# A change to a kernel

A Trainium2 kernel in raw Bass. Each change is traced through the code before it is run; then its result is given, and at the end why.

## The inputs

From the reference program:

~~~python
D_MODEL = 1024
BATCH = 1
SEQ = 512
DEPTH = 2
DEC_BATCH = 8
DEC_SEQ = 4
PAST_LEN = 512
PAGE_SIZE = 128
N_EVEN = (DEPTH + 1) // 2
N_ODD = DEPTH // 2
SSM_HEADS = 16
SSM_HEAD_DIM = 64
D_SSM = SSM_HEADS * SSM_HEAD_DIM
SSM_GROUPS = 2
D_STATE = 128
SSD_CONV = 4
SSD_CHUNK = 128
CONV_DIM = D_SSM + 2 * SSM_GROUPS * D_STATE
ATT_HEADS = 16
ATT_HEAD_DIM = 64
D_ATT = ATT_HEADS * ATT_HEAD_DIM
Q_BLOCK = 128
SB_SCALE = ATT_HEAD_DIM ** -0.5
SB_BIAS_INIT = -6.0
_S0 = D_SSM
_S1 = _S0 + CONV_DIM
_S2 = _S1 + SSM_HEADS
_S3 = _S2 + D_ATT
_S4 = _S3 + D_ATT
SPLIT_EVEN = (_S0, _S1, _S2, _S3, _S4)
IN_EVEN = _S4 + D_ATT
D_SC = D_MODEL
SC_WIDTH = 3
N_EXPERT_GROUPS = 4
EXPERTS_PER_GROUP = 8
N_EXPERTS = N_EXPERT_GROUPS * EXPERTS_PER_GROUP
TOP_K = 2
D_EXPERT = 256
RMS_EPS = 1e-6
kernel_name = "hybrid_ssd_stickbreak_shortconv_hmoe_step"
~~~

The reference program's inputs, by name, type and shape:

~~~text
x_prompt: float32 [1, 512, 1024]
x_sample: float32 [8, 4, 1024]
c_prompt: float32 [1, 1024]
c_sample: float32 [8, 1024]
state_ssm: float32 [1, 8, 16, 64, 128]
state_ssd_conv: float32 [1, 8, 3, 1536]
cache_k: float32 [1, 40, 128, 16, 64]
cache_v: float32 [1, 40, 128, 16, 64]
page_table: int32 [8, 4]
state_short_conv: float32 [1, 8, 2, 1024]
ada_w: float32 [2, 1024, 6144]
ada_b: float32 [2, 6144]
ln_mix_g: float32 [2, 1024]
ln_ffn_g: float32 [2, 1024]
mix_w_in: float32 [1, 1024, 5648]
mix_w_out: float32 [1, 2048, 1024]
ssd_conv_w: float32 [1, 4, 1536]
ssd_conv_b: float32 [1, 1536]
ssd_dt_bias: float32 [1, 16]
ssd_a_log: float32 [1, 16]
ssd_d: float32 [1, 16]
ssd_norm_g: float32 [1, 1024]
sb_bias: float32 [1, 16]
sc_w_in: float32 [1, 1024, 3072]
sc_conv_w: float32 [1, 3, 1024]
sc_w_out: float32 [1, 1024, 1024]
moe_w_group: float32 [2, 1024, 4]
moe_b_group: float32 [2, 4]
moe_w_router: float32 [2, 1024, 32]
moe_b_router: float32 [2, 32]
moe_w_gate: float32 [2, 32, 1024, 256]
moe_w_up: float32 [2, 32, 1024, 256]
moe_w_down: float32 [2, 32, 256, 1024]
final_g: float32 [1024]
~~~

## The kernel

This version passes the check below. Parts that the changes do not touch are left out, as marked.

~~~python
from contextlib import ExitStack
import concourse.bass as bass
from concourse import mybir
F32 = mybir.dt.float32
F32R = mybir.dt.float32r
I32 = mybir.dt.int32
ALU = mybir.AluOpType
ACT = mybir.ActivationFunctionType
AX_X = mybir.AxisListType.X
P = 128
D = 1024
KT = D // P
TP = 512
NB, NQ = 8, 4
TS = NB * NQ
# ... lines 16 to 20 left out
H, HD = 16, 64
# ... lines 22 to 26 left out
CAP = 64
OVB = -(-((2 * T - 1) // CAP) // 4) * 4
NBLK = NE + OVB
# ... lines 30 to 36 stand in the diff
                  ("d_skip", 8), ("norm_g", 8), ("sc_w", 24), ("dt_bias", 16), ("a_log", 16), ("sb_bias", 16),
                  ("router_b", 72), ("sb_rows", 1), ("before", NQ), ("own_head", 8)):
    COLS[_name] = (_at, _at + _n)
    _at += _n
N_SMALL = _at
class Chain:
    def __init__(self, eng, sem):
        self.eng, self.sem, self.n = eng, sem, 0
    def did(self, ins):
        ins.then_inc(self.sem, 1)
        self.n += 1
        return ins
    def settle(self):
        if self.n:
            self.eng.wait_ge(self.sem, self.n)
    def step(self, ins):
        self.did(ins)
        self.settle()
class Trunk:
    def __init__(self, nc, ctx, io):
        self.nc, self.ctx, self.io = nc, ctx, io
        self.phase_sems = []
        self.offset = {}
        sb = self.sb
        self.xT = sb("xT", [P, KT, T])
        self.hT = sb("hT", [P, KT, T])
        self.mod = sb("mod", [P, 96, NC9])
        self.small = sb("small", [P, N_SMALL])
        self.ident = sb("ident", [P, P])
        self.ones = sb("ones", [P, P])
        self.neg_ones = sb("neg_ones", [P, P])
        self.neg_tri = sb("neg_tri", [P, P])
        self.tri_le = sb("tri_le", [P, P])
# ... lines 70 to 82 left out
    def sb(self, name, shape, dt=F32, ctx=None):
        self.offset[name] = -(-self.nc.sbuf_base // 32) * 32
        return (ctx or self.ctx).enter_context(self.nc.sbuf_tensor(name, shape, dt))
# ... lines 86 to 103 left out
def phase_constants(k, ada):
    nc, io = k.nc, k.io
    cT = k.cT
    loaded, made, cond_ready = k.sem("loaded"), k.sem("made"), k.sem("cond_ready")
    cond_loaded, padded = k.sem("cond_loaded"), k.sem("padded")
    with nc.Block() as block:
# ... lines 110 to 130 left out
        def _(pool):
# ... lines 132 to 141 left out
            def keep(m, pattern, base, mult, op, fill):
                own.did(nc.gpsimd.affine_select(out=m, in_=m, pattern=pattern, base=base, channel_multiplier=mult,
                                                compare_op=op, fill=fill))
# ... lines 145 to 173 left out
    def __init__(self, k, name, kt, w, ctx, held_at=None):
# ... lines 175 to 187 left out
        self.first, self.ahead = w.rearrange("(k p) n -> p k n", p=P), False
# ... lines 189 to 203 left out
        self.w_z, self.first = (w.rearrange("(k p) n -> p k n", p=P) for w in (w_z, w_x))
# ... lines 205 to 207 left out
        self.ready, self.upper, self.lower, self.used, self.kept = (
            k.sem("zp_" + n) for n in ("ready", "upper", "lower", "used", "kept"))
# ... lines 210 to 259 left out
class Begun:
# ... lines 261 to 263 left out
    def products(self, pe, slots, x_hi, x_lo, low, count):
# ... lines 265 to 268 left out
        for j in range(KT):
            pe.wait_ge(low, count(j))
            for t in range(2):
                f = slice(t * P, (t + 1) * P)
                for h in range(2):
                    cols = slice(h * HALF, (h + 1) * HALF)
                    for n, (w, x) in enumerate(((slots.hi[0], x_hi), (slots.hi[0], x_lo), (slots.lo[0], x_hi))):
                        last = nc.tensor.matmul(self.ps[0][t][:, h, 0:HALF], w[:, j, f], x[:, j, cols],
                                                start=(j == 0 and n == 0), stop=(j == KT - 1 and n == 2),
                                                skip_group_check=True)
                if j == KT - 1:
                    last.then_inc(k.mm_done[0][t], 1)
def phase_project(k, name, kt, parts, slots=None, next_w=None, begun=None):
    nc = k.nc
    base = k.rounds
# ... lines 284 to 386 left out
def copies_to(nc, dst, first=0, pad=0):
# ... lines 388 to 391 left out
class AdaWeights:
    COLS = 2048
    def __init__(self, k, name, parts, slots, ctx, at=None):
# ... lines 395 to 402 left out
        self.used, self.copied, self.turned, self.out, self.folded = (
            k.sem(f"{name}_{n}") for n in ("used", "copied", "turned", "out", "folded"))
# ... lines 405 to 441 left out
def phase_start(k, ada, h_hi, slots, begun):
# ... lines 443 to 446 left out
    with ExitStack() as ctx:
# ... lines 448 to 452 left out
        with nc.Block() as block:
# ... lines 454 to 480 left out
            def _(act):
                nc.scalar.preload_act_table_set("sqrt_and_others")
                for j in range(KT):
                    dst = sq[:, j - 1, :] if j else k.acc[:, :]
# ... lines 485 to 492 left out
                for j in range(KT):
                    act.wait_ge(s["scaled"], j + 1)
                    nc.scalar.activation(h_hi[:, j, 0:TP], k.hT[:, j, 0:TP], ACT.Identity,
                                         bias=k.mod[:, shift0 + j, 0:1]).then_inc(s["high"], 1)
# ... lines 497 to 502 left out
            def _(dve):
# ... lines 504 to 521 left out
                def scale(j):
# ... lines 523 to 576 left out
def phase_attention_prompt(k, vtok, mixT, qn, kn, ada):
# ... lines 578 to 593 left out
    with ExitStack() as ctx:
# ... lines 595 to 605 left out
        def ring(tile, step, e, cols=None):
# ... lines 607 to 609 left out
        def beside(tile, step, e, cols=None):
# ... lines 611 to 615 left out
        with nc.Block() as block:
# ... lines 617 to 761 left out
            def _(pool):
                def mask(d, done):
                    nc.gpsimd.affine_select(out=d, in_=d, pattern=[[1, P]], base=0, channel_multiplier=-1,
                                            compare_op=ALU.is_gt, fill=0.0).then_inc(done, 1)
# ... lines 766 to 776 left out
def phase_attention_sample(k, mixT, qn, kn, zs, h_hi, held):
# ... lines 778 to 791 left out
    with ExitStack() as ctx:
# ... lines 793 to 813 left out
        bias = k.col("sb_rows", 0)
        def groups():
            return [(slice(32 * (2 * bb + o), 32 * (2 * bb + o) + 32), bb, 4 * o) for bb in range(2) for o in range(2)]
        with nc.Block() as block:
# ... lines 818 to 845 left out
            def _(pe):
# ... lines 847 to 852 left out
                for t in range(ROUNDS):
                    for j in range(4):
                        for r, bb, j0 in groups():
                            last = nc.tensor.matmul(zn_ps[r, t * NQ:(t + 1) * NQ], qz[:, j0 + j, 2 * t + bb, :],
                                                    kn[:, j0 + j, 2 * t + bb, :], start=(j == 0), stop=(j == 3),
                                                    skip_group_check=True)
# ... lines 859 to 876 left out
                def sums(t):
# ... lines 878 to 917 left out
            def _(dve):
# ... lines 919 to 948 left out
                def running(t):
                    own.did(V.tensor_copy(sp_t[:, t % 2, 0:1], sp_n[:, t, 0:1]))
                    dve.wait_ge(s["ln"], t + 1)
                    own.did(V.scalar_tensor_tensor(out=sp_t[:, t % 2, 1:1 + KEYS], in0=z_ps[t % 2][:, :], scalar=bias,
                                                   in1=sp_t[:, t % 2, 1:1 + KEYS], op0=ALU.add, op1=ALU.max))
                    own.settle()
                    own.step(V.tensor_tensor_scan(cum[:, t % 2, :], sp_t[:, t % 2, :], sp_t[:, t % 2, :], 0.0, ALU.add,
                                                  ALU.bypass))
                    if t >= 2:
                        dve.wait_ge(s["tr"], t - 1)
                    V.scalar_tensor_tensor(out=w_t[:, t % 2, :], in0=z_ps[t % 2][:, :], scalar=bias,
                                           in1=cum[:, t % 2, 1:1 + KEYS], op0=ALU.add, op1=ALU.subtract)\
                     .then_inc(s["arg"], 1)
# ... lines 962 to 1037 left out
def phase_ssd_project(k, xc, zs, dt_tok, h_hi, held):
    nc, io = k.nc, k.io
    loaded, kept_done, stored, own_d, mult, conv, sample = (
# ... lines 1041 to 1044 left out
    base = k.rounds
    with ExitStack() as ctx:
# ... lines 1047 to 1060 left out
        def begin(sp):
            sp.dma_start(held.raw[1][:, :, :], held.first[:, :, 256:512]).then_inc(k.w_ready[1], 16)
# ... lines 1063 to 1066 left out
        def there(eng, step):
            for t in range(2):
                eng.wait_ge(k.ps_free[step % 2][t], base + step // 2 + 2)
# ... lines 1070 to 1080 left out
        def conv_vector(dve, step):
# ... lines 1082 to 1090 left out
            nc.vector.tensor_tensor(w_dt_lo[:, :, :], w_dt[:, :, :], w_dt_hi[:, :, :], ALU.subtract).then_inc(split, 1)
# ... lines 1092 to 1097 left out
        def silu(act, step):
            act.wait_ge(conv, 6 * (step + 1))
            for i in (2 * step, 2 * step + 1):
                nc.scalar.activation(xc[:, i, 0:TP], xc[:, i, 0:TP], ACT.Silu, bias=k.col("conv_b", i)).then_inc(act_done, 1)
# ... lines 1102 to 1116 left out
        with nc.Block() as block:
# ... lines 1118 to 1138 left out
            def _(dve):
# ... lines 1140 to 1152 left out
                bias = k.small[:, COLS["dt_bias"][0]:COLS["dt_bias"][1]]
# ... lines 1154 to 1171 left out
                own.step(V.tensor_scalar(w1[:, :, :], w1[:, :, :], 1.0, 1.0e-30, ALU.subtract, ALU.max))
# ... lines 1173 to 1180 left out
            def _(act):
# ... lines 1182 to 1188 left out
                nc.scalar.activation(u[:, :, :], u[:, :, :], ACT.Exp).then_inc(l_done, 1)
# ... lines 1190 to 1192 left out
def phase_ssd(k, xc, hi_late, mixT, dt_tok):
    nc, io = k.nc, k.io
    UNITS = [(0, q) for q in range(4)] + [(1, q) for q in range(4)] + [(4, 0)]
    UNITS += [(2, q) for q in range(4)] + [(3, q) for q in range(4)]
# ... lines 1197 to 1202 stand in the diff
               4: [(2, 0)], 5: [(2, 1), (4, 0)], 6: [(2, 2), (4, 1)], 7: [(2, 3), (4, 2), (4, 3)],
               9: [(3, 0)], 10: [(3, 1)], 11: [(3, 2)], 12: [(3, 3)]}
    SUMS_AT, TURN_SUMS_AT = {9: (0, 1), 10: (2, 3)}, {11: (0, 1), 12: (2, 3)}
# ... lines 1206 to 1208 left out
    for step in range(N):
# ... lines 1210 to 1212 left out
        for t in TURN_SUMS_AT.get(step, ()):
            turn_no["sums", t] = len(turn_no)
    cb_no = {c: i for i, c in enumerate((0, 1, 2, 4, 3))}
    bank_no = {("chunk", 0): 0, ("chunk", 1): 1, ("sums", 0): 2, ("sums", 1): 2, ("sums", 2): 3, ("sums", 3): 3,
# ... lines 1217 to 1225 stand in the diff
    with ExitStack() as ctx:
        x_tok = nc.alloc_sbuf_tensor_at("x_tok", [P, 2, D], F32, offset=k.offset["hold"])
        b_tok = k.sb("b_tok", [P, 2, 2 * NS], ctx=ctx)
        xdt = nc.alloc_sbuf_tensor_at("xdt", [P, 2, D], F32, offset=k.offset["hold"] + 8192)
        x4 = nc.alloc_sbuf_tensor_at("x4", [TS, D], F32, offset=k.offset["hT"])
        xd4 = nc.alloc_sbuf_tensor_at("xd4", [TS, D], F32, offset=k.offset["hT"] + 4096)
        bm = nc.alloc_sbuf_tensor_at("bm", [TS, NB, 2 * NS], F32, offset=k.offset["hT"] + 8192)
        zeros = nc.alloc_sbuf_tensor_at("ss_zeros", [P, 256], F32, offset=k.offset["hT"] + 16384)
        b4 = nc.alloc_sbuf_tensor_at("b4", [TS, 2 * NS], F32, offset=k.offset["qn"])
        dA = k.sb("dA", [P, TT, H], ctx=ctx)
        neg_a = k.sb("neg_a", [P, H], ctx=ctx)
        to_end = k.sb("to_end", [P, TT, H], ctx=ctx)
        cd = k.sb("cd", [P, 4, H], ctx=ctx)
        cds = k.sb("cds", [P, NB, H], ctx=ctx)
# ... lines 1240 to 1246 stand in the diff
        dec = k.sb("dec", [P, 2, 4 * P], ctx=ctx)
# ... lines 1248 to 1253 stand in the diff
        sst = k.sb("sst", [P, NB, D], ctx=ctx)
        ac_ps = k.ps("ss_acps", [P, 512], ctx)
        tr_ps = k.ps("ss_trps", [P, 512], ctx)
        bc_ps = k.ps("ss_bc", [P, 512], ctx)
        seg_ps = k.ps("ss_seg", [P, 512], ctx)
        y_ps = [k.ps(f"ss_y{i}", [P, 512], ctx) for i in range(2)]
        st_ps = [k.ps(f"ss_st{i}", [P, 512], ctx) for i in range(2)]
        def tokens(c):
            return TOK[c]
        def x_of(c):
            return x4[:, :] if c == 4 else x_tok[:, c % 2, :]
        def xdt_of(c):
            return xd4[:, :] if c == 4 else xdt[:, c % 2, :]
        def by_head(ap):
            return ap.rearrange("p (h e) -> p h e", e=HD)
        def dec_of(i):
            return dec[:, i % 2, :].rearrange("p (h t) -> p h t", t=P)
        def e_of(i):
            return e_t[:, i % 3, :].rearrange("p (h t) -> p h t", t=P)
        with nc.Block() as block:
            @block.sync
            def _(sp):
                sp.dma_start(sst[:, :, :], io["ssm_state"]).then_inc(s["sload"], 16)
                sp.wait_ge(s["zeroed"], 1)
# ... lines 1278 to 1289 left out
            def _(pe):
                pe.wait_ge(s["made"], 4)
                pe.wait_ge(s["dA"], 2)
# ... lines 1293 to 1301 stand in the diff
                        pe.wait_ge(s["trc"], turn_no[c, part])
                    g0, g1 = GROUPS[part]
                    for i in range(g0, g1):
                        last = nc.tensor.transpose(tr_ps[0:n, (i - g0) * P:(i - g0 + 1) * P], xc[:, i, a:a + n],
                                                   k.ident[:, :])
# ... lines 1307 to 1313 stand in the diff
                            last = nc.tensor.matmul(ac_ps[0:n, 256 + g * P:256 + g * P + n], xc[:, 8 + g, a:a + n],
                                                    xc[:, 10 + g, a:a + n], start=True, stop=True)
# ... lines 1316 to 1335 stand in the diff
                    pe.wait_ge(s["m"], i + 1)
                    if i >= 2:
                        pe.wait_ge(s["yo"], i - 1)
                    if c == 4:
                        y = y_ps[i % 2][:, 0:KT * TS].rearrange("p (j t) -> p j t", t=TS)
                        for h in range(H):
                            r = slice(64 * (h % 2), 64 * (h % 2) + 64)
                            last = nc.tensor.matmul(y[r, h // 2, :], xd4[:, h * HD:(h + 1) * HD], dec[0:TS, i % 2, h * TS:(h + 1) * TS],
# ... lines 1344 to 1351 stand in the diff
                        r = slice(64 * (h % 2), 64 * (h % 2) + 64)
                        y = y_ps[i % 2][r, (h // 2) * P:(h // 2) * P + P]
                        f = slice((4 * q + h) * HD, (4 * q + h + 1) * HD)
                        last = nc.tensor.matmul(y, xdt[:, c % 2, f], dec_of(i)[:, h, :], start=True, stop=(c == 0),
                                                skip_group_check=True)
                        if c:
                            last = nc.tensor.matmul(y, st[:, (c - 1) % 2, f], e_of(i)[:, h, :], start=False,
                                                    stop=True, skip_group_check=True)
                    last.then_inc(s["y"], 1)
                def state_product(c):
                    pe.wait_ge(s["xw"], cb_no[c] + 1)
                    for g in range(2):
                        if bank_no["chunk", c]:
                            pe.wait_ge(emptied[g], bank_no["chunk", c])
                        nc.tensor.matmul(st_ps[g][:, :], b_tok[:, c % 2, g * NS:(g + 1) * NS],
                                         x_tok[:, c % 2, g * 512:(g + 1) * 512], start=True, stop=True)\
# ... lines 1368 to 1374 stand in the diff
                        for g in range(2):
                            r = slice(32 * (2 * bb + g), 32 * (2 * bb + g) + 32)
                            b = 2 * t + bb
                            last = nc.tensor.matmul(st_ps[t % 2][r, :], e4[:, b, 8 * g:8 * g + 8, :].rearrange("p h q -> p (h q)"),
                                                    sst[:, b, g * 512:(g + 1) * 512], start=True, stop=True,
                                                    skip_group_check=True)
                    last.then_inc(filled[t % 2], 1)
                def turn_sample_sums(t):
                    pe.wait_ge(s["oc"], t + 1)
                    pe.wait_ge(s["trc"], turn_no["sums", t])
                    nc.tensor.transpose(tr_ps[:, 0:P], oc[:, t, :, :].rearrange("p d e -> p (d e)"), k.ident[:, :])\
                      .then_inc(s["tr"], 1)
                def update_product(b):
                    if b == 0:
                        pe.wait_ge(s["bm"], 1)
                        pe.wait_ge(s["xw"], cb_no[4] + 1)
# ... lines 1391 to 1396 left out
                for i in range(FIRST_UPDATE + NB):
                    if i < N:
                        decay_sums(i)
                    if 1 <= i <= N:
# ... lines 1401 to 1408 left out
                    if i < N and UNITS[i][1] == 1:
                        state_product(UNITS[i][0])
# ... lines 1411 to 1413 left out
            def _(dve):
                own = Chain(dve, s["own_d"])
                V = nc.vector
                dve.wait_ge(s["aexp"], 1)
                own.step(V.tensor_scalar(neg_a[:, :], neg_a[:, :], -1.0, None, ALU.mult))
                V.tensor_tensor(dA[:, :, :], dt_tok[:, :, :], neg_a[:, :].unsqueeze(1).to_broadcast([P, TT, H]),
                                ALU.mult).then_inc(s["dA"], 1)
# ... lines 1421 to 1426 stand in the diff
                        dve.wait_ge(s["trc"], turn_no[c, 1] + 1)
                        if 2 <= c < 4:
                            dve.wait_ge(s["y"], POS[c - 2, 3] + 1)
                        V.tensor_tensor(by_head(xdt_of(c)), by_head(x_of(c)),
                                        dt_tok[0:n, c, :].unsqueeze(2).to_broadcast([n, H, HD]), ALU.mult)\
                         .then_inc(s["xdt"], 1)
# ... lines 1433 to 1439 stand in the diff
                        dve.wait_ge(s["cb"], cb_no[c] + 1)
                        if 2 <= c < 4:
                            dve.wait_ge(s["m"], POS[c - 2, 3] + 1)
                        both = ac_ps[0:n, 256:512].rearrange("p (g l) -> p g l", g=2)[:, :, 0:n]
                        below = (k.tri_same if c == 4 else k.tri_le)[:, :].unsqueeze(1).to_broadcast([n, 2, n])
                        V.tensor_tensor(cbs4[:, :, :] if c == 4 else cbs[:, c % 2, :, :], both, below, ALU.mult)\
                         .then_inc(s["cbc"], 1)
                def weigh(i):
                    c, q = UNITS[i]
                    dve.wait_ge(s["decx"], i + 1)
                    dve.wait_ge(s["cbc"], cb_no[c] + 1)
                    if c == 4:
                        d = dec[0:TS, i % 2, :].rearrange("p (g h t) -> p g h t", g=2, t=TS)
                        w = cbs4[:, :, :].unsqueeze(2).to_broadcast([TS, 2, 8, TS])
                    else:
                        d = dec_of(i)
                        w = cbs[:, c % 2, q // 2, :].unsqueeze(1).to_broadcast([P, 4, P])
                    V.tensor_tensor(d, d, w, ALU.mult).then_inc(s["m"], 1)
                def skip(i):
                    c, q = UNITS[i]
                    a, n = tokens(c)
                    dve.wait_ge(s["y"], i + 1)
# ... lines 1462 to 1467 left out
                    for t in range(2):
                        j = 2 * q + t
                        ins = V.scalar_tensor_tensor(out=mixT[:, j, a:a + n], in0=xc[:, j, a:a + n],
                                                     scalar=k.col("d_skip", j), in1=y_ps[i % 2][:, t * P:t * P + n],
                                                     op0=ALU.mult, op1=ALU.add)
                        if t == 0:
                            own.did(ins)
                        else:
                            ins.then_inc(s["yo"], 1)
                def decay_state(c):
# ... lines 1478 to 1481 left out
                    if c >= 2:
                        dve.wait_ge(s["y"], POS[c - 1, 3] + 1)
                    own.step(V.tensor_tensor(by_head(st[:, c % 2, :]), by_head(st[:, (c - 1) % 2, :]),
                                             cd[:, c, :].unsqueeze(2).to_broadcast([P, H, HD]), ALU.mult))
                def add_state(c):
                    for g in range(2):
# ... lines 1488 to 1491 left out
                        else:
                            ins = V.tensor_tensor(st[:, c % 2, f], st[:, c % 2, f], st_ps[g][:, :], ALU.add)
                        ins.then_inc(emptied[g], 1)
                def own_sums(t):
                    dve.wait_ge(filled[t % 2], bank_no["sums", t] + 1)
# ... lines 1497 to 1500 left out
                    dve.wait_ge(emptied[t % 2], bank_no["sums", t] + 1)
# ... lines 1502 to 1504 left out
                def place_sums(t):
                    dve.wait_ge(s["tr"], turn_no["sums", t] + 1)
                    turned = tr_ps[:, 0:P].rearrange("p (b j g q) -> p b j g q", b=2, g=2, q=NQ)
                    for g in range(2):
                        r = slice(64 * g, 64 * g + 64)
                        for bb in range(2):
                            a = TP + NQ * (2 * t + bb)
                            ins = V.tensor_copy(mixT[r, 0:KT, a:a + NQ], turned[r, bb, :, g, :])
                            if g and bb:
                                ins.then_inc(s["trc"], 1)
                            else:
                                own.did(ins)
                def sample_result():
                    own.settle()
                    dve.wait_ge(s["yo"], SAMPLE + 1)
                    dve.wait_ge(s["trc"], turn_no["sums", ROUNDS - 1] + 1)
                    V.tensor_tensor(mixT[:, 0:KT, TP:T], mixT[:, 0:KT, TP:T], skip4[:, :, :], ALU.add)\
                     .then_inc(s["turned"], 1)
# ... lines 1523 to 1530 left out
                for i in range(FIRST_UPDATE + NB):
# ... lines 1532 to 1537 left out
                    if i < N and UNITS[i][1] == 1:
                        decay_state(UNITS[i][0])
                    for t in SUMS_AT.get(i, ()):
                        own_sums(t)
                    if i < N and UNITS[i][1] == 1:
                        add_state(UNITS[i][0])
# ... lines 1544 to 1549 left out
                own.settle()
                dve.wait_ge(s["turned"], 1)
                dve.wait_ge(s["yo"], N)
            @block.scalar
            def _(act):
                nc.scalar.activation(neg_a[:, :], k.small[:, COLS["a_log"][0]:COLS["a_log"][1]], ACT.Exp)\
                  .then_inc(s["aexp"], 1)
                def keep(c, part):
# ... lines 1558 to 1560 left out
                            act.wait_ge(filled[g], bank_no["chunk", c - 2] + 1)
                    g0, g1 = GROUPS[part]
                    act.wait_ge(s["tr"], turn_no[c, part] + 1)
# ... lines 1564 to 1592 stand in the diff
                nc.scalar.activation(cd[:, :, :], ac_ps[:, 80:144].rearrange("p (c h) -> p c h", h=H), ACT.Exp)\
                  .then_inc(s["aexp"], 1)
# ... lines 1595 to 1609 stand in the diff
                act.wait_ge(s["upper"], 4)
            @block.gpsimd
            def _(pool):
                own = Chain(pool, s["own_p"])
                own.step(nc.gpsimd.memset(tri_gt[:, :], 1.0))
                nc.gpsimd.affine_select(out=tri_gt[:, :], in_=tri_gt[:, :], pattern=[[-1, P]], base=0,
# ... lines 1616 to 1626 stand in the diff
                            hh = slice(8 * g, 8 * g + 8)
                            w = xc[:, 10 + g, a:a + n].rearrange("p (b q) -> p b q", q=NQ).unsqueeze(1)
                            ins = nc.gpsimd.tensor_tensor(e4[:, :, hh, :].rearrange("p b h q -> p h b q"), by_row[:, hh, :, :],
                                                          w.to_broadcast([P, 8, NB, NQ]), ALU.mult)
                            if g:
                                ins.then_inc(s["cs"], 1)
                            else:
                                own.did(ins)
                        own.settle()
# ... lines 1636 to 1638 left out
                    nc.gpsimd.tensor_tensor(e, e, w, ALU.mult).then_inc(s["cs"], 1)
                for i in range(N):
                    with_c(i)
                    if i == 4:
                        nc.gpsimd.tensor_tensor(mat4[:, :, :], k.tri_same[:, :].unsqueeze(1).to_broadcast([TS, H, TS]),
                                                dA[0:TS, 4, :].unsqueeze(2).to_broadcast([TS, H, TS]), ALU.mult)\
                          .then_inc(s["mat4"], 1)
# ... lines 1646 to 1649 left out
                    if i == 7:
                        pool.wait_ge(s["trc"], turn_no[4, 2] + 1)
# ... lines 1652 to 1654 left out
                    for b in DECAY_AT.get(i, ()):
                        pool.wait_ge(filled[(b // 2) % 2], bank_no["sums", b // 2] + 1)
# ... lines 1657 to 1659 left out
class GatedHalf:
    def __init__(self, k, zs, mixT, mix_r, hi_gated, xc, slots):
        self.k, self.zs, self.mixT, self.mix_r, self.hi, self.xc, self.slots = k, zs, mixT, mix_r, hi_gated, xc, slots
        (self.gated, self.squared, self.added, self.mean, self.eps, self.root, self.rstd, self.spread, self.scaled,
         self.high, self.low, self.turn_low, self.turn_high, self.w_half, self.hi_half, self.lo_half) = (
            k.sem("gn_" + n) for n in ("gated", "squared", "added", "mean", "eps", "root", "rstd", "spread", "scaled",
# ... lines 1666 to 1685 left out
    def spread_out(self, pe):
# ... lines 1687 to 1693 left out
        last.then_inc(self.spread, 1)
    def first_block(self, pe, ps, x_hi, x_lo, base):
        k, nc = self.k, self.k.nc
        hi, lo = self.slots.hi[0], self.slots.lo[0]
        upper, lower = range(KT, 2 * KT), range(KT)
        def add(t, tiles, w, x, start=False, stop=False):
            f = slice(t * P, (t + 1) * P)
            for h in range(2):
                for j in tiles:
                    last = nc.tensor.matmul(ps[t][:, h, 0:HALF], w[:, j, f], x(j)[:, h * HALF:(h + 1) * HALF],
                                            start=start and j == tiles[0], stop=stop and j == tiles[-1],
                                            skip_group_check=True)
# ... lines 1706 to 1708 left out
        pe.wait_ge(k.ps_free[0][0], base + 1)
        add(0, upper, hi, x_hi, start=True)
        self.statistics(pe)
        pe.wait_ge(k.ps_free[0][1], base + 1)
        add(1, upper, hi, x_hi, start=True)
# ... lines 1714 to 1720 left out
        pe.wait_ge(k.w_hi[0], base + 1)
# ... lines 1722 to 1724 left out
        pe.wait_ge(k.w_lo[0], base + 1)
# ... lines 1726 to 1730 left out
    def vector_part(self, dve, x_hi):
        k, V = self.k, self.k.nc.vector
# ... lines 1733 to 1751 left out
        V.tensor_tensor(lo[0][:, half, :], raw[0][:, half, :], hi[0][:, half, :], ALU.subtract).then_inc(self.lo_half, 1)
# ... lines 1753 to 1766 left out
        dve.wait_ge(self.spread, 1)
# ... lines 1768 to 1772 left out
        V.tensor_tensor(lo[0][:, half, :], raw[0][:, half, :], hi[0][:, half, :], ALU.subtract).then_inc(k.w_lo[0], 1)
        for j in range(KT):
            dve.wait_ge(self.high, j + 1)
            V.tensor_tensor(self.mix_r[:, j, :], mixT[:, j, :], x_hi(j), ALU.subtract).then_inc(self.low, 1)
# ... lines 1777 to 1797 left out
def phase_out_project(k, name, kt, x_hi, x_lo, layer, chunk, slots, lead=None):
# ... lines 1799 to 1801 left out
    base = k.rounds
# ... lines 1803 to 1805 left out
    own_d, summed, squared, added = (k.sem(f"{name}_{n}") for n in ("own", "summed", "squared", "added"))
    with ExitStack() as ctx:
# ... lines 1808 to 1813 left out
        with nc.Block() as block:
# ... lines 1815 to 1881 left out
            def _(act):
# ... lines 1883 to 1891 left out
                for n in range(BLOCKS):
                    if n + 1 < BLOCKS:
                        high(n + 1)
                    for j in (2 * n, 2 * n + 1):
# ... lines 1896 to 1899 left out
                        dst = sq[:, j % 2, :] if j else k.acc[:, :]
                        nc.scalar.activation(dst, k.xT[:, j, :], ACT.Square).then_inc(squared, 1)
                act.wait_ge(squared, KT)
class Norm:
# ... lines 1904 to 1906 left out
        self.stat_ps, self.bc_ps = stat_ps, bc_ps
        self.mean, self.eps, self.root, self.rstd, self.spread, self.scaled, self.shifted, self.own_s = (
            k.sem(f"{name}_{n}") for n in ("mean", "eps", "root", "rstd", "spread", "scaled", "shifted", "own"))
        self.sample = k.sem(f"{name}_sample")
    def statistics(self, pe):
# ... lines 1912 to 1916 left out
        for i, (a, m) in enumerate(TOK):
            dst = self.bc_ps[0][:, a:a + m] if i < 4 else self.bc_ps[1][:, 0:m]
# ... lines 1919 to 1925 left out
    def shift(self, act, j):
        k = self.k
        act.wait_ge(self.scaled, j + 1)
        k.nc.scalar.activation(k.hT[:, j, 0:TP], k.hT[:, j, 0:TP], ACT.Identity,
                               bias=k.mod[:, self.layer * 48 + self.chunk * KT + j, 0:1]).then_inc(self.shifted, 1)
    def reciprocal_root(self, dve):
        V = self.k.nc.vector
# ... lines 1933 to 1938 left out
    def scale(self, dve, j):
# ... lines 1940 to 1944 left out
        k, V = self.k, self.k.nc.vector
        own = Chain(dve, self.own_s)
# ... lines 1947 to 1953 left out
def phase_short_conv(k, gT, h_hi, buf, slots, next_w, begun):
    nc, io = k.nc, k.io
    own_d, kept_done, mult, conv, cu = (k.sem("sc_" + n) for n in ("own", "kept", "mult", "conv", "cu"))
# ... lines 1957 to 2024 left out
        half.last = PER * (STEPS - 1)
        phase_out_project(k, "out1", KT, half.hi, half.lo, 1, 2, slots, half)
class ConvHalf:
# ... lines 2028 to 2043 left out
    def upper(self, act, a, z):
# ... lines 2045 to 2054 left out
    def first_block(self, pe, ps, x_hi, x_lo, base):
# ... lines 2056 to 2058 left out
        for tiles in (range(0, self.last), range(self.last, KT)):
            pe.wait_ge(self.low, tiles[-1] + 1)
            for t in range(2):
# ... lines 2062 to 2064 left out
                for h in range(2):
                    cols = slice(h * HALF, (h + 1) * HALF)
                    for j in tiles:
                        for n, (w, x) in enumerate(((hi, x_hi), (hi, x_lo), (lo, x_hi))):
                            last = nc.tensor.matmul(ps[t][:, h, 0:HALF], w[:, j, f], x(j)[:, cols],
                                                    start=(j == 0 and n == 0), stop=(j == KT - 1 and n == 2),
                                                    skip_group_check=True)
# ... lines 2072 to 2090 left out
def phase_route(k, layer, r, ahead):
# ... lines 2092 to 2097 left out
    with ExitStack() as ctx:
        sb = lambda n, shape, dt=F32: k.sb(nm + n, shape, dt, ctx=ctx)
# ... lines 2100 to 2136 left out
        with nc.Block() as block:
# ... lines 2138 to 2141 left out
            def _(pool):
# ... lines 2143 to 2151 left out
                own.step(nc.gpsimd.affine_select(out=valid[:, :], in_=valid[:, :], pattern=[[-P, TT]], base=T - 1,
                                                 channel_multiplier=-1, compare_op=ALU.is_ge, fill=0.0))
# ... lines 2154 to 2354 left out
        self.gu.append(k.nc.alloc_sbuf_tensor_at(f"ex{layer}_gu_h", [P, 2, KT, DE], F32, offset=k.offset["hT"]))
# ... lines 2356 to 2369 left out
        last = self.SLOTS - 1
# ... lines 2371 to 2381 left out
        sb = lambda n, shape, dt=F32: k.sb(nm + n, shape, dt, ctx=ctx)
# ... lines 2383 to 2393 left out
        done = {n: k.sem(f"{nm}a{n}") for n in ("tr", "he", "gu", "sg", "hid", "htp", "ht", "y", "yo")}
# ... lines 2395 to 2498 left out
            sems = {n: k.sem(f"{nm}{pass_name}{n}") for n in ("tr", "he", "gu", "sg", "hid", "htp", "ht", "y", "yo")}
# ... lines 2500 to 2512 left out
                        pool.wait_ge(sems["tr"], n - 1)
# ... lines 2514 to 2526 left out
                        last.then_inc(sems["tr"], 1)
# ... lines 2528 to 2548 left out
                        dve.wait_ge(sems["tr"], i * MORE + (b + 1))
# ... lines 2550 to 2617 left out
def phase_combine(k, layer, r, h_hi=None, slots=None, buf=None, begun=None):
# ... lines 2619 to 2627 left out
    with ExitStack() as ctx:
# ... lines 2629 to 2642 left out
        with nc.Block() as block:
# ... lines 2644 to 2683 left out
                def spread(tiles, part):
                    pe.wait_ge(s["rstd"], part + 1)
                    for t in tiles:
                        a, m = TOK[t]
                        last = nc.tensor.matmul(bc[:, a:a + m], rs[0:m, t:t + 1].to_broadcast([m, P]),
                                                k.ident[0:m, 0:m], start=True, stop=True, skip_group_check=True)
                    last.then_inc(s["spread"], 1)
# ... lines 2691 to 2734 left out
            def _(dve):
# ... lines 2736 to 2748 left out
                def residual(t):
                    a, m = TOK[t]
                    dve.wait_ge(s["tr"], t + 1)
                    if t < 4:
                        for j in range(KT):
                            ins = V.scalar_tensor_tensor(out=k.xT[:, j, a:a + m], in0=tr_ps[t % 2][:, j, :],
# ... lines 2755 to 2894 left out
    before = (np.arange(NQ)[None] < p % NQ).astype(np.float32)
# ... lines 2896 to 2941 left out
~~~

## The check

Each version is built for the chip and then run in the instruction-level simulator with its race detector on. The run must end, and the outputs must be finite and agree with the reference within bounds. A version can fail by a data race, a semaphore race, a deadlock, NaN or inf, wrong values, a read of memory that it has not written, or a refusal by the build. The simulator fills memory that was never written with NaN and refuses most reads of bytes that still belong to an earlier tile.

## Change 1, to the kernel above

~~~diff
--- before.py
+++ after.py
@@ -30,7 +30,7 @@
 MAXQ = (T - 1) // CAP
 EPS = 1e-6
 BIG = 1.0e6
-NO_DECAY = -1.0e4
+NO_WAY = -1.0e30
 COLS = {}
 _at = 0
 for _name, _n in (("ada_b", 96), ("ln_mix", 16), ("ln_ffn", 16), ("final_g", 8), ("conv_w", 48), ("conv_b", 12),
@@ -1197,6 +1197,7 @@
     N = len(UNITS)
     POS = {u: i for i, u in enumerate(UNITS)}
     SAMPLE = POS[4, 0]
+    FIRST_E = 4
     ROUNDS = NB // 2
     GROUPS = ((0, 4), (4, 8), (8, 10))
     PREPARE = {0: [(1, 0)], 1: [(1, 1)], 2: [(1, 2)], 3: [(1, 3)],
@@ -1217,9 +1218,9 @@
                ("chunk", 2): 4, ("chunk", 3): 8}
     for b in range(NB):
         bank_no["update", b] = 5 + b if b < 3 else 6 + b
-    names = ("made", "tr", "trc", "dA", "ac_mm", "aexp", "own_d", "xdt", "xw", "cb", "cbc", "mat", "mat4", "sums",
+    names = ("made", "tr", "trc", "dA", "ac_mm", "aexp", "own_d", "xdt", "xw", "cb", "cbc", "mat4", "sums", "segs",
              "e", "decx", "m", "cs", "y", "yo", "sload", "stored", "bm", "skip4", "decayed", "oc", "masked", "own_p",
-             "zeroed", "turned", "upper")
+             "zeroed", "turned", "upper", "pick", "aT_mm", "aT_lo_in", "aT")
     s = {n: k.sem("ss_" + n) for n in names}
     filled = [k.sem(f"ss_filled{g}") for g in range(2)]
     emptied = [k.sem(f"ss_emptied{g}") for g in range(2)]
@@ -1240,7 +1241,12 @@
         dAm = k.sb("dAm", [TS, NB, H], ctx=ctx)
         tri_gt = k.sb("tri_gt", [P, P], ctx=ctx)
         gt_same = k.sb("gt_same", [TS, TS], ctx=ctx)
-        mat = k.sb("ss_mat", [P, 2, 4, P], ctx=ctx)
+        run_T = k.sb("ss_runT", [48, TP], F32R, ctx=ctx)
+        dA_twice = k.sb("dA_twice", [P, 4, 48], ctx=ctx)
+        pick_f, pick = k.sb("ss_pickf", [48, H], ctx=ctx), k.sb("ss_pick", [48, H], F32R, ctx=ctx)
+        run_neg = k.sb("ss_runneg", [P, 4, H], ctx=ctx)
+        ident_r, above_r = k.sb("ss_ident_r", [P, P], F32R, ctx=ctx), k.sb("ss_above_r", [P, P], F32R, ctx=ctx)
+        above_f = nc.alloc_sbuf_tensor_at("ss_above_f", [P, P], F32, offset=k.offset["hT"] + 16384)
         mat4 = k.sb("ss_mat4", [TS, H, TS], ctx=ctx)
         cbs = k.sb("cbs", [P, 2, 2, P], ctx=ctx)
         cbs4 = k.sb("cbs4", [TS, 2, TS], ctx=ctx)
@@ -1248,6 +1254,7 @@
         e_t = k.sb("e_t", [P, 3, 4 * P], ctx=ctx)
         e4 = nc.alloc_sbuf_tensor_at("e4", [P, NB, H, NQ], F32, offset=k.offset["acc"])
         om = k.sb("ss_om", [P, 8, HD], ctx=ctx)
+        run_hi = nc.alloc_sbuf_tensor_at("ss_runhi", [48, TP], F32R, offset=k.offset["ss_om"])
         oc = k.sb("ss_oc", [P, ROUNDS, 2, HD], ctx=ctx)
         skip4 = nc.alloc_sbuf_tensor_at("skip4", [P, KT, TS], F32, offset=k.offset["kn"])
         st = k.sb("st", [P, 2, D], ctx=ctx)
@@ -1293,9 +1300,15 @@
                 for c in range(4):
                     nc.tensor.matmul(ac_ps[:, c * H:(c + 1) * H], tri_gt[:, :], dA[:, c, :], start=True, stop=True)
                 nc.tensor.matmul(ac_ps[0:TS, 64:80], gt_same[:, :], dA[0:TS, 4, :], start=True, stop=True)
+                nc.tensor.matmul(ac_ps[:, 288:352], k.tri_le[:, :], dA[:, 0:4, :], start=True, stop=True)
                 nc.tensor.matmul(ac_ps[:, 80:144], k.ones[:, :], dA[:, 0:4, :], start=True, stop=True)
                 nc.tensor.matmul(ac_ps[:, 160:288], k.ones[0:TS, :], dAm[:, :, :], start=True, stop=True)\
                   .then_inc(s["ac_mm"], 1)
+                pe.wait_ge(s["pick"], 2)
+                for c in range(4):
+                    last = nc.tensor.matmul(seg_ps[0:48, c * P:(c + 1) * P], dA_twice[:, c, :], k.tri_le[:, :], start=True,
+                                            stop=True)
+                last.then_inc(s["aT_mm"], 1)
                 def turn(c, part):
                     a, n = tokens(c)
                     if turn_no[c, part]:
@@ -1307,7 +1320,7 @@
                     last.then_inc(s["tr"], 1)
                     if part == 2:
                         if c == 0:
-                            pe.wait_ge(s["aexp"], 5)
+                            pe.wait_ge(s["aexp"], 6)
                         else:
                             pe.wait_ge(s["cbc"], cb_no[c])
                         for g in range(2):
@@ -1316,20 +1329,34 @@
                         last.then_inc(s["cb"], 1)
                 def decay_sums(i):
                     c, q = UNITS[i]
+                    if c:
+                        if i > FIRST_E:
+                            pe.wait_ge(s["e"], i - FIRST_E)
+                    elif i == 0:
+                        pe.wait_ge(s["aT"], 2)
                     if c == 4:
                         pe.wait_ge(s["mat4"], 1)
-                        ones, above, m = k.ones[0:TS, :], tri_gt[0:TS, 0:TS], mat4[:, :, :].rearrange("p h t -> p (h t)")
-                    else:
-                        n = 4 * c + q
-                        pe.wait_ge(s["mat"], 4 * (n + 1))
-                        ones, above, m = k.ones[:, :], tri_gt[:, :], mat[:, n % 2, :, :].rearrange("p h t -> p (h t)")
-                    if i:
-                        pe.wait_ge(s["e"], i)
-                    nc.tensor.matmul(bc_ps[:, :], ones, m, start=True, stop=True).then_inc(s["sums"], 1)
+                        m = mat4[:, :, :].rearrange("p h t -> p (h t)")
+                        nc.tensor.matmul(bc_ps[:, :], k.ones[0:TS, :], m, start=True, stop=True).then_inc(s["sums"], 1)
+                        pe.wait_ge(s["decx"], i)
+                        nc.tensor.matmul(seg_ps[0:TS, :], tri_gt[0:TS, 0:TS], m, start=True, stop=True)\
+                          .then_inc(s["segs"], 1)
+                        return
+                    def running(dst, h, start):
+                        return nc.tensor.matmul(dst[:, h * P:(h + 1) * P],
+                                                pick[:, 4 * q + h:4 * q + h + 1].to_broadcast([48, P]),
+                                                run_T[:, c * P:(c + 1) * P], start=start, stop=True, skip_group_check=True)
+                    if c:
+                        for h in range(4):
+                            last = running(bc_ps, h, True)
+                        last.then_inc(s["sums"], 1)
                     if i:
                         pe.wait_ge(s["decx"], i)
-                    nc.tensor.matmul(seg_ps[0:TS if c == 4 else P, :], above, m, start=True, stop=True)\
-                      .then_inc(s["sums"], 1)
+                    nc.tensor.matmul(seg_ps[:, :], ident_r[:, :], above_r[:, :].unsqueeze(1).to_broadcast([P, 4, P]),
+                                     start=True, stop=False, skip_group_check=True)
+                    for h in range(4):
+                        last = running(seg_ps, h, False)
+                    last.then_inc(s["segs"], 1)
                 def outputs(i):
                     c, q = UNITS[i]
                     n = tokens(c)[1]
@@ -1344,8 +1371,8 @@
                                                     start=True, stop=True, skip_group_check=True)
                         last.then_inc(s["y"], 1)
                         return
-                    pe.wait_ge(s["cs"], i + 1)
                     if c:
+                        pe.wait_ge(s["cs"], i - FIRST_E + 1)
                         for g in range(2):
                             pe.wait_ge(emptied[g], bank_no["chunk", c - 1] + 1)
                     for h in (0, 1, 2, 3):
@@ -1368,7 +1395,7 @@
                           .then_inc(filled[g], 1)
                 def sample_sums(t):
                     if t == 0:
-                        pe.wait_ge(s["cs"], SAMPLE + 1)
+                        pe.wait_ge(s["cs"], SAMPLE - FIRST_E + 1)
                         pe.wait_ge(s["sload"], 16)
                     pe.wait_ge(emptied[t % 2], bank_no["sums", t])
                     for bb in range(2):
@@ -1421,6 +1448,8 @@
                 dve.wait_ge(s["dA"], 1)
                 V.tensor_tensor(dAm[:, :, :], dA[0:TS, 4, :].unsqueeze(1).to_broadcast([TS, NB, H]),
                                 k.member[:, :].unsqueeze(2).to_broadcast([TS, NB, H]), ALU.mult).then_inc(s["dA"], 1)
+                dve.wait_ge(s["aT_lo_in"], 1)
+                V.tensor_tensor(run_T[32:48, :], seg_ps[32:48, :], run_hi[32:48, :], ALU.subtract).then_inc(s["aT"], 1)
                 def prepare(c, part):
                     n = tokens(c)[1]
                     if part == 2:
@@ -1433,7 +1462,7 @@
                     if part == 3:
                         dve.wait_ge(s["xdt"], cb_no[c] + 1)
                         if c == 0:
-                            dve.wait_ge(s["aexp"], 5)
+                            dve.wait_ge(s["aexp"], 6)
                         V.tensor_tensor(by_head(x_of(c)), by_head(xdt_of(c)),
                                         to_end[0:n, c, :].unsqueeze(2).to_broadcast([n, H, HD]), ALU.mult)\
                          .then_inc(s["xw"], 1)
@@ -1564,29 +1593,32 @@
                     rows = b4[:, :] if c == 4 else b_tok[:, c % 2, :]
                     dst = x_of(c)[:, g0 * P:g1 * P] if part < 2 else rows
                     nc.scalar.activation(dst, tr_ps[0:n, 0:(g1 - g0) * P], ACT.Copy).then_inc(s["trc"], 1)
-                def spread(i):
-                    c, q = UNITS[i]
-                    n = 4 * c + q
-                    if n >= 2:
-                        act.wait_ge(s["sums"], 2 * (POS[(n - 2) // 4, (n - 2) % 4] + 1))
-                    for h in range(4):
-                        nc.scalar.activation(mat[:, n % 2, h, :], k.tri_le[:, :], ACT.Copy,
-                                             scale=dA[:, c, 4 * q + h:4 * q + h + 1]).then_inc(s["mat"], 1)
                 def exponentials(i):
                     n = TS if UNITS[i][0] == 4 else P
                     if i >= 2:
                         act.wait_ge(s["y"], i - 1)
                     if i == SAMPLE + 3:
-                        act.wait_ge(s["cs"], SAMPLE + 1)
-                    act.wait_ge(s["sums"], 2 * i + 1)
-                    nc.scalar.activation(e_t[:, i % 3, :], bc_ps[:, :], ACT.Exp).then_inc(s["e"], 1)
-                    act.wait_ge(s["sums"], 2 * i + 2)
-                    nc.scalar.activation(dec[0:n, i % 2, :], seg_ps[0:n, :], ACT.Exp).then_inc(s["decx"], 1)
-                act.wait_ge(s["dA"], 1)
-                spread(0)
+                        act.wait_ge(s["cs"], SAMPLE - FIRST_E + 1)
+                    c, q = UNITS[i]
+                    if c:
+                        act.wait_ge(s["sums"], i - FIRST_E + 1)
+                        nc.scalar.activation(e_t[:, i % 3, :], bc_ps[:, :], ACT.Exp).then_inc(s["e"], 1)
+                    act.wait_ge(s["segs"], i + 1)
+                    if c == 4:
+                        nc.scalar.activation(dec[0:n, i % 2, :], seg_ps[0:n, :], ACT.Exp).then_inc(s["decx"], 1)
+                        return
+                    for h in range(4):
+                        last = nc.scalar.activation(dec_of(i)[:, h, :], seg_ps[:, h * P:(h + 1) * P], ACT.Exp,
+                                                    bias=run_neg[:, c, 4 * q + h:4 * q + h + 1])
+                    last.then_inc(s["decx"], 1)
+                act.wait_ge(s["ac_mm"], 1)
+                nc.scalar.activation(run_neg[:, :, :], ac_ps[:, 288:352].rearrange("p (c h) -> p c h", h=H), ACT.Copy,
+                                     scale=-1.0).then_inc(s["aexp"], 1)
+                act.wait_ge(s["aT_mm"], 1)
+                nc.scalar.activation(run_hi[32:48, :], seg_ps[32:48, :], ACT.Copy).then_inc(s["aT_lo_in"], 1)
+                nc.scalar.activation(run_T[0:32, :], seg_ps[0:32, :], ACT.Copy).then_inc(s["aT"], 1)
                 for part in range(2):
                     keep(0, part)
-                act.wait_ge(s["ac_mm"], 1)
                 nc.scalar.activation(to_end[:, 0:4, :], ac_ps[:, 0:64].rearrange("p (c h) -> p c h", h=H), ACT.Exp)\
                   .then_inc(s["aexp"], 1)
                 nc.scalar.activation(to_end[0:TS, 4, :], ac_ps[0:TS, 64:80], ACT.Exp).then_inc(s["aexp"], 1)
@@ -1595,15 +1627,14 @@
                 nc.scalar.activation(cds[:, :, :], ac_ps[:, 160:288].rearrange("p (b h) -> p b h", h=H), ACT.Exp)\
                   .then_inc(s["aexp"], 1)
                 keep(0, 2)
+                act.wait_ge(s["aexp"], 6)
                 for i in range(N):
-                    if i + 1 < N and UNITS[i + 1][0] < 4:
-                        spread(i + 1)
                     exponentials(i)
                     for c, part in PREPARE.get(i, ()):
                         if part < 3:
                             keep(c, part)
                 act.wait_ge(s["decx"], N)
-                act.wait_ge(s["cs"], N)
+                act.wait_ge(s["cs"], N - FIRST_E)
                 act.wait_ge(s["cb"], len(cb_no))
                 for j in range(4):
                     nc.scalar.activation(hi_late[:, 8 + j, :], mixT[:, KT + j, :], ACT.Copy).then_inc(s["upper"], 1)
@@ -1616,11 +1647,28 @@
                                         channel_multiplier=1, compare_op=ALU.is_gt, fill=0.0).then_inc(s["made"], 2)
                 nc.gpsimd.tensor_tensor(gt_same[:, :], k.same[:, :], k.tri_same[:, :], ALU.subtract)\
                   .then_inc(s["made"], 2)
+                own.did(nc.gpsimd.memset(dA_twice[:, :, 16:32], 0.0))
+                own.step(nc.gpsimd.memset(pick_f[:, :], 0.0))
+                for first in (0, 32):
+                    own.step(nc.gpsimd.affine_select(out=pick_f[:, :], in_=pick_f[:, :], pattern=[[-1, H]], base=-first,
+                                                     channel_multiplier=1, compare_op=ALU.not_equal, fill=1.0))
+                nc.gpsimd.tensor_copy(pick[:, :], pick_f[:, :]).then_inc(s["pick"], 1)
+                own.step(nc.gpsimd.memset(above_f[:, :], 0.0))
+                own.step(nc.gpsimd.affine_select(out=above_f[:, :], in_=above_f[:, :], pattern=[[1, P]], base=0,
+                                                 channel_multiplier=-1, compare_op=ALU.is_ge, fill=NO_WAY))
+                own.did(nc.gpsimd.tensor_copy(above_r[:, :], above_f[:, :]))
+                own.did(nc.gpsimd.tensor_copy(ident_r[:, :], k.ident[:, :]))
+                pool.wait_ge(s["dA"], 1)
+                own.did(nc.gpsimd.tensor_copy(dA_twice[:, :, 0:16], dA[:, 0:4, :]))
+                own.settle()
+                nc.gpsimd.tensor_copy(dA_twice[:, :, 32:48], dA[:, 0:4, :]).then_inc(s["pick"], 1)
                 nc.gpsimd.memset(zeros[:, :], 0.0).then_inc(s["zeroed"], 1)
                 def with_c(i):
                     c, q = UNITS[i]
                     a, n = tokens(c)
-                    pool.wait_ge(s["e"], i + 1)
+                    if c == 0:
+                        return
+                    pool.wait_ge(s["e"], i - FIRST_E + 1)
                     if c == 4:
                         by_row = e_t[:, i % 3, :].rearrange("p (h b q) -> p h b q", h=H, b=NB)
                         for g in range(2):
~~~

### Trace

1. Hunks in order.
 - `NO_DECAY` becomes `NO_WAY = -1.0e30`, and `FIRST_E = 4` is added.
 - Semaphore `mat` goes; `segs`, `pick`, `aT_mm`, `aT_lo_in` and `aT` arrive.
 - SBUF `mat` goes. `run_T`, `dA_twice`, `pick_f`, `pick`, `run_neg`, `ident_r` and `above_r` arrive, with aliases `above_f` (hT+16384) and `run_hi` (on `ss_om`).
 - PE: a new matmul into `ac_ps[:, 288:352]`, four into `seg_ps[0:48]`, `aexp` 5 to 6, a rewritten `decay_sums`, and shifted `cs` counts.
 - DVE: a subtraction into `run_T[32:48]`, and `aexp` 6.
 - ACT: `spread` goes, new copies come, and Exp takes a bias per head.
 - Pool: builds of `pick`, `above_r`, `ident_r` and `dA_twice`; `with_c` returns for c == 0.

2. Names and space. No printed line uses `NO_DECAY`; a use in a left-out line would be a NameError and cannot be seen. `mat` frees 2·4·128·4 = 4096 bytes. The additions are 2048 + 768 + 64 + 64 + 256 + 512 + 512 = 4224, a growth of 128 bytes; the total cannot be formed. `k.offset["ss_om"]` is set by `om = k.sb("ss_om", ...)` on the line before. `run_hi` needs 2048 bytes and `om` has 8·64·4 = 2048.

3. `above_f` alias. It takes 512 bytes at hT+16384, under `zeros` (1024 bytes). `bm` ends at 8192 + 8·256·4 = 16384, so it does not meet them. Could `memset(zeros)` land before `above_r` has been copied? The copy is `own.did(...)`, and `own.settle()` stands before the last `dA_twice` copy and thus before the memset. Closed.

4. Pool values. `pick_f` is zeroed and settled. The affine value is p - h - first, and `not_equal` with fill 1.0 puts ones at p = h and then at p = 32 + h; each is an `own.step`. `above_f` is kept at 0 where t - p >= 0 and filled with -1e30 elsewhere. `dA_twice` has dA in 0:16, zeros in 16:32 and dA in 32:48; its copies follow `pool.wait_ge(s["dA"], 1)`. All 48 columns are written. `pick` reaches 2 only on the last copy, after the settle, so PE's `wait_ge(s["pick"], 2)` covers `pick`, `ident_r`, `above_r` and `dA_twice`.

5. `ac_ps` region. Columns 288:352 overlap the CB block at 256:512. Can CB overwrite them before `run_neg` is taken? ACT's `aexp` increments are neg_a 1, run_neg 2, to_end 3, to_end of the samples 4, cd 5 and cds 6. PE waits for 6 before the first CB matmul. Columns 160:288 and 288:352 do not overlap each other. Each matmul there is a complete group, so clearing the bank's bits harms none. Closed.

 `decay_state` reads `cd`, whose count moved from 4 to 5; one of its waits is left out. DVE's `prepare(0, 3)` waits for `aexp` 6, which includes `cd` if it precedes the first `decay_state`, as the chunk order implies. `cds` is read on Pool after `filled` of the sums. Those need `cs`, and so `e`, which ACT issues only after its own wait for `aexp` 6.

6. Start of the new path. PE writes `seg_ps[0:48]` and posts `aT_mm`. ACT copies rows 32:48 to `run_hi` (`aT_lo_in`), then rows 0:32 to `run_T`. DVE, after `aT_lo_in`, reads `seg_ps[32:48]` while ACT may still read `seg_ps[0:32]`. Is that a bank conflict? ACT is in quadrant 0 and DVE in quadrant 1. The Trainium skill's PSUM page says that different quadrants of one bank run clean. ACT's read of quadrant 1 is over, since `aT_lo_in` is on it. DVE has one PSUM and one SBUF input, both starting at partition 32.

 `aT` gets one increment from ACT and one from DVE; PE waits for the full 2, so no partial count can meet it. That wait also orders both reads before `seg_ps` is rewritten at i = 0.

7. Deadlock in the prologue. Pool needs dA 1 from DVE, which needs neg_a from ACT. PE needs made 4, dA 2 and then pick 2. ACT needs ac_mm and aT_mm. DVE needs aT_lo_in. Then PE turns (0,0) and (0,1), ACT keeps them and runs the `aexp` Exps. In `turn(0, 2)` the `tr` increment comes before the wait for `aexp` 6. No cycle.

8. Mathematics. `run_neg[s] = -sum_{k<=s} dA`, by lhsT `tri_le`. `run_T` rows 0:16 hold the rounded prefix sum, 16:32 zero, 32:48 the remainder; `pick` adds row h and row 32+h. `dec = exp(above + run[t] - run[s])` for partition s, which is the old sum over k in (s, t]. For t < s the old value was exp(0), masked by `cbs`; now it is exp(-1e30) = 0. The products 0 · -1e30 are zero and finite, and no infinity appears. The high and low parts keep the rounding error small beside a single F32R value. Columns of `pick` are 4q+h and chunk c takes `c*P`; both match.

9. PSUM accumulation in `seg_ps`. The first matmul has start=True over all 512 columns and 128 partitions, so every bit is set. The four that follow use start=False on disjoint 128-column slices and add. None clears the bank between. In `bc_ps` each h uses start=True on its own columns and nothing accumulates after it. The contraction is 48 against 128, both from partition 0, in program order on PE. The moving operand [P,4,P] into [P,512] has the form of the existing `dA[:, 0:4, :]` matmul. Both operands are F32R. A step-0 F32R stationary operand is not ruled out by the Trainium skill, and `rs[...].to_broadcast([m, P])` is the same form in the combine phase at another dtype; a builder rule for F32R remains a small risk.

10. Counts in the loop. `sums` and `e` increase only from i = 4.
 - i = 0: no `bc_ps`; `segs` 1; ACT waits segs >= 1; decx 1.
 - i = 4, unit (1,0): no e wait, first use of `bc_ps`; sums 1; ACT waits 4 - 4 + 1 = 1; e 1; Pool waits e >= 1; cs 1; `outputs` waits cs >= 1.
 - i = 5: PE waits e >= 1, the read of i = 4.
 - i = 8, samples: e >= 4, mat4 1; sums 5; decx >= 8; segs 9. `sample_sums` waits cs >= 5.
 - i = 16: e >= 12; sums 13; segs 17. The last wait, cs >= 17 - 4 = 13, equals the 13 units with c != 0.
 Pool builds mat4 after `with_c(4)`, which needs only unit 4, so PE at 8 gets it.

11. Reuse of buffers. `e_t[i % 3]`: ACT at i waits y >= i-1, so outputs(i-3) and its `cs` are past; at i = 11 the sample slot has its extra wait, cs >= 5. `dec[i % 2]`: y >= i-1 covers outputs(i-2). `seg_ps`: PE waits decx >= i. `om` later takes `run_hi`'s bytes, but only for sums at step 9 onward, after PE's wait on `aT`, which DVE's read precedes.

12. Four Exps, one increment. Only the last of the four posts `decx`; can the first three still be in flight when DVE's `weigh` reads? The Trainium skill calls ScalarE's queue strict FIFO, and the per-slice writes precede the last one on that engine. The Pool code publishes both halves of `e4` by one `cs` on the second, the same shape of ordering. `run_neg` as a bias, a same-engine read that needs a wait, has `act.wait_ge(s["aexp"], 6)` before the loop. Closed, with slight doubt about the detector's treatment of ACT.

13. Weighing. No failing line was found. The riskiest new access is the overwriting of `seg_ps` at i = 0 after split reads by ACT and DVE, closed by `pe.wait_ge(s["aT"], 2)`. What remains is the F32R broadcast stationary, the 128 bytes of growth and the unseen `NO_DECAY`. The forecast is a pass.

Verdict before the run: it passes the check (chance of passing: 80 in 100).

### Result

The version passed the check. It also gave the right result on a Trainium2 chip.

## Why change 1 passed

A near version produced NaN or inf:

~~~text
NonfiniteError: dt.float32@ss_bc_set+256:[[512, 128], [1, 128]]_acted has 44 nonfinite elements, 0.2685546875%
~~~

From that version to this one (the hunks that bear on the fault; 7 others are left out):

~~~diff
--- before.py
+++ after.py
@@ -31,5 +31,5 @@
 EPS = 1e-6
 BIG = 1.0e6
-NO_DECAY = -1.0e4
+NO_WAY = -1.0e30
 COLS = {}
 _at = 0
@@ -1245,4 +1246,6 @@
         pick_f, pick = k.sb("ss_pickf", [48, H], ctx=ctx), k.sb("ss_pick", [48, H], F32R, ctx=ctx)
         run_neg = k.sb("ss_runneg", [P, 4, H], ctx=ctx)
+        ident_r, above_r = k.sb("ss_ident_r", [P, P], F32R, ctx=ctx), k.sb("ss_above_r", [P, P], F32R, ctx=ctx)
+        above_f = nc.alloc_sbuf_tensor_at("ss_above_f", [P, P], F32, offset=k.offset["hT"] + 16384)
         mat4 = k.sb("ss_mat4", [TS, H, TS], ctx=ctx)
         cbs = k.sb("cbs", [P, 2, 2, P], ctx=ctx)
@@ -1328,24 +1330,32 @@
                 def decay_sums(i):
                     c, q = UNITS[i]
+                    if c:
+                        if i > FIRST_E:
+                            pe.wait_ge(s["e"], i - FIRST_E)
+                    elif i == 0:
+                        pe.wait_ge(s["aT"], 2)
                     if c == 4:
                         pe.wait_ge(s["mat4"], 1)
                         m = mat4[:, :, :].rearrange("p h t -> p (h t)")
-                        pe.wait_ge(s["decx"], i - 1)
-                        nc.tensor.matmul(run_ps[i % 2][:, :], k.ones[0:TS, :], m, start=True, stop=True)
+                        nc.tensor.matmul(bc_ps[:, :], k.ones[0:TS, :], m, start=True, stop=True).then_inc(s["sums"], 1)
                         pe.wait_ge(s["decx"], i)
-                        nc.tensor.matmul(run_ps[1 - i % 2][0:TS, :], tri_gt[0:TS, 0:TS], m, start=True, stop=True)\
-                          .then_inc(s["sums"], 1)
+                        nc.tensor.matmul(seg_ps[0:TS, :], tri_gt[0:TS, 0:TS], m, start=True, stop=True)\
+                          .then_inc(s["segs"], 1)
                         return
-                    if i == 0:
-                        pe.wait_ge(s["aT"], 2)
-                    elif i == SAMPLE + 1:
+                    def running(dst, h, start):
+                        return nc.tensor.matmul(dst[:, h * P:(h + 1) * P],
+                                                pick[:, 4 * q + h:4 * q + h + 1].to_broadcast([48, P]),
+                                                run_T[:, c * P:(c + 1) * P], start=start, stop=True, skip_group_check=True)
+                    if c:
+                        for h in range(4):
+                            last = running(bc_ps, h, True)
+                        last.then_inc(s["sums"], 1)
+                    if i:
                         pe.wait_ge(s["decx"], i)
-                    elif i >= 2:
-                        pe.wait_ge(s["decx"], i - 1)
+                    nc.tensor.matmul(seg_ps[:, :], ident_r[:, :], above_r[:, :].unsqueeze(1).to_broadcast([P, 4, P]),
+                                     start=True, stop=False, skip_group_check=True)
                     for h in range(4):
-                        last = nc.tensor.matmul(run_ps[i % 2][:, h * P:(h + 1) * P],
-                                                pick[:, 4 * q + h:4 * q + h + 1].to_broadcast([48, P]),
-                                                run_T[:, c * P:(c + 1) * P], start=True, stop=True, skip_group_check=True)
-                    last.then_inc(s["sums"], 1)
+                        last = running(seg_ps, h, False)
+                    last.then_inc(s["segs"], 1)
                 def outputs(i):
                     c, q = UNITS[i]
@@ -1474,7 +1484,4 @@
                         d = dec_of(i)
                         w = cbs[:, c % 2, q // 2, :].unsqueeze(1).to_broadcast([P, 4, P])
-                        V.scalar_tensor_tensor(out=d, in0=d, scalar=1.0, in1=w, op0=ALU.min, op1=ALU.mult)\
-                         .then_inc(s["m"], 1)
-                        return
                     V.tensor_tensor(d, d, w, ALU.mult).then_inc(s["m"], 1)
                 def skip(i):
@@ -1592,13 +1599,15 @@
                         act.wait_ge(s["y"], i - 1)
                     if i == SAMPLE + 3:
-                        act.wait_ge(s["cs"], SAMPLE + 1)
-                    act.wait_ge(s["sums"], i + 1)
-                    nc.scalar.activation(e_t[:, i % 3, :], run_ps[i % 2][:, :], ACT.Exp).then_inc(s["e"], 1)
+                        act.wait_ge(s["cs"], SAMPLE - FIRST_E + 1)
                     c, q = UNITS[i]
+                    if c:
+                        act.wait_ge(s["sums"], i - FIRST_E + 1)
+                        nc.scalar.activation(e_t[:, i % 3, :], bc_ps[:, :], ACT.Exp).then_inc(s["e"], 1)
+                    act.wait_ge(s["segs"], i + 1)
                     if c == 4:
-                        nc.scalar.activation(dec[0:n, i % 2, :], run_ps[1 - i % 2][0:n, :], ACT.Exp).then_inc(s["decx"], 1)
+                        nc.scalar.activation(dec[0:n, i % 2, :], seg_ps[0:n, :], ACT.Exp).then_inc(s["decx"], 1)
                         return
                     for h in range(4):
-                        last = nc.scalar.activation(dec_of(i)[:, h, :], run_ps[i % 2][:, h * P:(h + 1) * P], ACT.Exp,
+                        last = nc.scalar.activation(dec_of(i)[:, h, :], seg_ps[:, h * P:(h + 1) * P], ACT.Exp,
                                                     bias=run_neg[:, c, 4 * q + h:4 * q + h + 1])
                     last.then_inc(s["decx"], 1)
@@ -1645,4 +1654,9 @@
                                                      channel_multiplier=1, compare_op=ALU.not_equal, fill=1.0))
                 nc.gpsimd.tensor_copy(pick[:, :], pick_f[:, :]).then_inc(s["pick"], 1)
+                own.step(nc.gpsimd.memset(above_f[:, :], 0.0))
+                own.step(nc.gpsimd.affine_select(out=above_f[:, :], in_=above_f[:, :], pattern=[[1, P]], base=0,
+                                                 channel_multiplier=-1, compare_op=ALU.is_ge, fill=NO_WAY))
+                own.did(nc.gpsimd.tensor_copy(above_r[:, :], above_f[:, :]))
+                own.did(nc.gpsimd.tensor_copy(ident_r[:, :], k.ident[:, :]))
                 pool.wait_ge(s["dA"], 1)
                 own.did(nc.gpsimd.tensor_copy(dA_twice[:, :, 0:16], dA[:, 0:4, :]))
~~~

The easiest place to break is the Exp that builds `dec`. The change computes the decay as `run[t] - run[s]`, with `run_neg` as the bias. For t < s this difference is minus a sum of decay terms, hence positive, and its Exp can pass fp32 range. The old form had an exponent of 0 there.

This version first puts `above_r` into all of `seg_ps` through `ident_r` (`start=True, stop=False`), 0 for t >= s and `NO_WAY` elsewhere. `running(seg_ps, h, False)` then adds the prefix sums onto it. For t < s Exp therefore sees about -1e30 and returns 0.

The near version had no such term. Its Exp read `run_ps[i % 2]`, and only afterwards did DVE clamp with `op0=ALU.min`. The message names `ss_bc_set+256:[[512, 128], [1, 128]]_acted`, which is a 128-column slice at column 256, likely head h = 2 of a unit with even i. 44 of 128·128 = 16384 elements is 0.2685546875%. The clamp came too late, because the check rejects the nonfinite activation result itself.

The seed works by a PSUM rule of the Trainium skill: a matmul with the first flag sets the bits of what it writes, and later ones without it add. The rule on nonfinite results comes from the message.

The trace in hindsight. The forecast was right. 

Steps 8 and 9 decided it: step 8 gives `exp(-1e30) = 0` for t < s, and step 9 closes the accumulation onto that mask. Step 8 never says that the bare difference is positive there, which is the risk the near version met. Step 13 names the `aT` wait as riskiest instead.

The pass settles the doubts about the F32R broadcast stationary operand, the 128 bytes of growth and an unseen use of `NO_DECAY`, and the detector's view of the four Exps in step 12. The chip result was right as well. In step 5 the order of `cd` before the first `decay_state` rested on left-out lines.

To carry over. When a masked decay is rewritten as a difference of prefix sums, check the sign of the exponent in the part that a later mask discards. The exponent there must be one whose Exp stays within fp32 range, since a clamp or a zero multiply after it comes too late for a check on nonfinite results.
